# A change to a kernel

A Trainium2 kernel in raw Bass. Each change is traced through the code before it is run; then its result is given, and at the end why.

## The inputs

From the reference program:

~~~python
D_MODEL = 1024
BATCH = 1
SEQ = 1024
DEPTH = 1
GRID_W = 64
CTX_LEN = 256
RWKV_WIDTH = 512
RWKV_HEAD = 64
RWKV_HEADS = RWKV_WIDTH // RWKV_HEAD
DECAY_LORA = 32
AAA_LORA = 32
GATE_LORA = 96
DIFF_WIDTH = D_MODEL - RWKV_WIDTH
DIFF_HEAD = 64
DIFF_HEADS = DIFF_WIDTH // (2 * DIFF_HEAD)
D_FF = 2816
CONV_W = 3
Q_BLOCK = 128
ROPE_THETA = 10000.0
NORM_EPS = 1e-6
LN_X_EPS = 64e-5
SUBLN_EPS = 1e-5
ATTN_SCALE = DIFF_HEAD ** -0.5
RWKV_SPLITS = (RWKV_WIDTH, 2 * RWKV_WIDTH, 3 * RWKV_WIDTH,
               3 * RWKV_WIDTH + DECAY_LORA, 3 * RWKV_WIDTH + DECAY_LORA + AAA_LORA)
RWKV_COLS = 3 * RWKV_WIDTH + DECAY_LORA + AAA_LORA + GATE_LORA
DIFF_QK = DIFF_HEADS * 2 * DIFF_HEAD
DIFF_V = DIFF_HEADS * 2 * DIFF_HEAD
IN_COLS = RWKV_COLS + 2 * DIFF_QK + DIFF_V
DEPTH_2 = 2
N_META = 16
N_MIXERS = 2
N_CONV_LAYERS = (DEPTH_2 + 1) // 2
N_GLA_LAYERS = DEPTH_2 // 2
DN_ALPHA = (2 * DEPTH_2) ** 0.25
DN_BETA = (8 * DEPTH_2) ** -0.25
LN_EPS = 1e-5
RMS_EPS = 1e-6
def setup_inputs(seed=0):
    out = dict(first_inputs(seed))
    for name, value in second_inputs(seed + 1).items():
        if name != "x":
            out[name + "_2"] = value
    return out
def setup_inputs(seed=0):
    import zlib
    import numpy as np
    out = dict(_drawn_inputs(seed))
    spreads = {}
    factors = {'g_pre_mix': 2.872,
     'g_post_mix': 3.077,
     'g_pre_ffn': 2.941,
     'g_post_ffn': 3.453,
     'w2_fwd': 7.788,
     'a0_fwd': 8.0,
     'w2_bwd': 8.0,
     'a0_bwd': 8.0,
     'ln_x_w': 5.985,
     'ln_x_b': 8.0,
     'lam_k1': 3.397,
     'lam_q2': 8.0,
     'subln_w': 4.074,
     'ffn_conv_b': 4.678,
     'conv_b_in_2': 8.0,
     'conv_b_dw_2': 8.0,
     'conv_norm_g_2': 8.0,
     'conv_norm_b_2': 8.0,
     'conv_b_out_2': 3.739,
     'gla_b_a_2': 8.0,
     'gla_norm_g_2': 8.0}
    for name, (base, spread) in spreads.items():
        noise = np.random.default_rng([zlib.crc32(name.encode()), seed]).standard_normal(out[name].shape)
        drawn = base * np.exp(spread * noise) if base else spread * noise
        out[name] = jnp.asarray(drawn.astype(out[name].dtype))
    for name, factor in factors.items():
        out[name] = (out[name] * factor).astype(out[name].dtype)
    return out
~~~

## The kernel

This version passes the check below. Parts that the changes do not touch are left out, as marked.

~~~python
from contextlib import ExitStack
from concourse import mybir
F32 = mybir.dt.float32
I32 = mybir.dt.int32
ALU = mybir.AluOpType
ACT = mybir.ActivationFunctionType
AX = mybir.AxisListType
P = 128
BANK = 512
D = 1024
KD = D // P
SEQ, CTX, META = 1024, 256, 16
RW, HEAD = 512, 64
LORA, GATE = 32, 96
DIFF = 512
RWKV_COLS = 3 * RW + 2 * LORA + GATE
FF = 2816
KF = FF // P
NT = SEQ // P
ALL = CTX + SEQ
DECAY = 0.6065306597126334
LAM_INIT = 0.8 - 0.6
# ... lines 23 to 25 left out
GK, GV = 128, 256
# ... lines 27 to 31 left out
SPANS = ((0, 512), (512, 1024), (1024, 1280))
RSPANS = ((0, CTX), (CTX, CTX + 512), (CTX + 512, ALL))
# ... lines 34 to 36 left out
    def then_inc(self, sem, by):
        return self
class Engine:
    def __init__(self, engine=None):
        self.e, self.covered = engine, {}
    def wait_ge(self, sem, value):
        if self.e is not None and self.covered.get(sem.name, 0) < value:
            self.covered[sem.name] = value
            self.e.wait_ge(sem, value)
    def dma_start(self, out, in_):
        return self.e.dma_start(out, in_) if self.e is not None else Unissued()
    def matmul(self, out, lhsT, rhs, start=True, stop=True):
        if self.e is None:
            return Unissued()
        return self.e.matmul(out, lhsT, rhs, start=start, stop=stop, skip_group_check=True)
    def activation(self, out, in_, func, scale=1.0, bias=0.0, accum=None):
        if self.e is None:
            return Unissued()
        kw = {} if accum is None else {"accum_out": accum}
        return self.e.activation(out, in_, func, bias=bias, scale=scale, **kw)
    def copy(self, out, in_):
        return self.e.tensor_copy(out, in_) if self.e is not None else Unissued()
# ... lines 59 to 62 left out
    def ts(self, out, a, s1, op0, s2=None, op1=None):
        if self.e is None:
            return Unissued()
        if op1 is None:
            return self.e.tensor_scalar(out, a, s1, None, op0)
        return self.e.tensor_scalar(out, a, s1, s2, op0, op1)
    def stt(self, out, a, s, b, op0, op1):
        return self.e.scalar_tensor_tensor(out, a, s, b, op0, op1) if self.e is not None else Unissued()
    def recip(self, out, a):
        return self.e.reciprocal(out, a) if self.e is not None else Unissued()
    def reduce(self, out, a, op, negate=False):
        if self.e is None:
            return Unissued()
        return self.e.tensor_reduce(out, a, AX.X, op, negate=negate)
# ... lines 77 to 80 left out
    def transpose(self, out, in_, ident=None):
        if self.e is None:
            return Unissued()
        return self.e.transpose(out, in_) if ident is None else self.e.transpose(out, in_, ident)
# ... lines 85 to 88 left out
    def select(self, out, in_, pattern, base, mult, op, fill=0.0):
# ... lines 90 to 93 left out
class Signal:
    def __init__(self, sem, by):
        self.sem, self.step, self.n, self.total, self.at = sem, by, 0, 0, {}
        self.numbered = False
    def tick(self, *key):
        self.n += self.step
        if key:
            self.note(*key)
        return self.sem, self.step
# ... lines 103 to 105 left out
    def by(self, *key):
        return self.sem, self.at[key] if self.numbered else self.at.get(key, 0)
    def now(self):
        return self.sem, self.n
    def final(self):
        return self.sem, self.total
# ... lines 112 to 118 left out
        self.turn, self.held, self.taken = -1, [None] * len(self.views), set()
    def take(self, *key):
        self.turn = (self.turn + 1) % len(self.views)
        before, self.held[self.turn] = self.held[self.turn], key
        assert key not in self.taken, key
        self.taken.add(key)
        self.place[key] = self.turn
        return self.views[self.turn], self.ended.get(before, [])
    def view(self, *key):
        return self.views[self.place.get(key, 0)]
    def end(self, key, *signals):
        self.ended[key] = signals
# ... lines 131 to 133 left out
    def take(self, n, **shape):
        n0, self.at = self.at, self.at + n
        assert self.at <= self.cols, (self.at, self.cols)
        return self.view(n0, n, **shape)
    def view(self, at, n, **shape):
        v = self.t[:, at:at + n]
        if shape:
            names = list(shape)
            v = v.rearrange("p (" + " ".join(names) + " rest) -> p " + " ".join(names) + " rest", **shape)
        return v
class Stage:
    def __init__(self, k, name):
        self.t, self.v, self.s, self.g = (k.new_signal(f"{name}_{e}_done") for e in ("tensor", "vector", "scalar", "pool"))
    def ends(self):
        return [x.final() for x in (self.t, self.v, self.s, self.g)]
STAGES = ("opening", "heads", "softmax", "project", "scan", "scanout", "mix", "up", "down", "conformer", "gla")
class Kernel:
    def __init__(self, nc, io, ctx):
        self.nc, self.io, self.ctx = nc, io, ctx
        cols = 53200
        self.sb = Arena(ctx.enter_context(nc.sbuf_tensor("sbuf_all", [P, cols], F32)), cols)
        self.ps = ctx.enter_context(nc.psum_tensor("psum_all", [P, 8 * BANK], F32))
# ... lines 156 to 158 left out
        self.bank = self.slots([self.ps[:, i * BANK:(i + 1) * BANK] for i in range(8)])
    def new_signal(self, name, by=1):
        s = Signal(self.ctx.enter_context(self.nc.semaphore(name)), by)
        self.signals.append(s)
        return s
    def dma(self, name):
        if name not in self.dmas:
            self.dmas[name] = self.new_signal(f"landed_{name}", 16)
        return self.dmas[name]
    def slots(self, views):
        self.rings.append(Slots(views))
        return self.rings[-1]
# ... lines 171 to 175 left out
def load_block(K, sy, key, w, c0, n, k0=0, k=KD):
# ... lines 177 to 182 left out
def open_block(K, eng, key, n, k=KD):
    eng.wait_ge(*K.dma(f"w{K.weights.place[key]}").by(*key))
    return block_view(K.weights.view(*key), n, k)
def open_bank(K, te, *key, ring=None):
    bank, ended = (ring or K.bank).take(*key)
    for s in ended:
        te.wait_ge(*s)
    return bank
def product(te, out, lhs, rhs, kt):
    for k in range(kt):
        done = te.matmul(out, lhs(k), rhs(k), start=k == 0, stop=k == kt - 1)
    return done
def parameter_groups(io):
# ... lines 196 to 210 left out
    last = [("conv_b_in", lines(io["conv_b_in_2"][0]), 24, P)]
# ... lines 212 to 215 left out
    sb, io = K.sb, K.io
    K.w_at = sb.at
    sb.take(3 * SLOT)
    K.weights = K.slots([sb.view(K.w_at + i * SLOT, SLOT) for i in range(3)])
    K.ident, K.ones = sb.take(P), sb.take(P)
    K.zero, K.spare = sb.view(42000, P), sb.view(42200, P * 7, m=7)
    K.staging = [sb.view(40000 + i * P, P) for i in range(7)]
    K.before_at = sb.at
    K.before, K.upto = sb.take(P), sb.take(P)
    K.later_at = sb.at
    K.later, K.from_ = sb.take(P), sb.take(P)
    K.level = {"upper": sb.take(P * 7, m=7), "lower": sb.take(P * 7, m=7)}
    K.heads = sb.take(P)
    K.groups = parameter_groups(io)
    total = sum(n for g in K.groups for _, _, n, _ in g)
    K.par = sb.take(total)
    K.col, K.par_at, K.group_at, at = {}, {}, [], 0
    for g in K.groups:
        K.group_at.append(at)
        for name, _, n, _ in g:
# ... lines 236 to 238 left out
    K.silu_c = sb.take(16).rearrange("p (k two) -> p k two", two=2)
    K.mod, K.modc = sb.take(48), sb.take(16)
    K.gs1, K.gs1c = sb.take(KD), sb.take(KD)
    K.hT_at = sb.at
    K.hT = sb.take(KD * ALL, k=KD)
    raw_at = 26200
    assert sb.at <= raw_at
    K.raw = sb.view(raw_at, 3 * 4 * D).rearrange("p (g i d) -> p g i d", g=3, i=4)
    K.raw_stat, K.raw_junk = sb.view(38500, 10), sb.view(38520, D)
    K.mod_row = [sb.view(43200 + i * 512, 512) for i in range(2)]
    K.silu_wide = sb.view(44300, KD * 32, k=KD)
    K.pick = sb.view(44560, 2)
    x = io["x"][0].rearrange("(i p) d -> p i d", p=P)
    cx = io["ctx"][0].rearrange("(i p) d -> p i d", p=P)
    K.row_groups = [(cx, 0, 2, 0), (x, 0, 4, CTX), (x, 4, 4, CTX + 512)]
# ... lines 254 to 260 left out
    for out, step, mult, op in ((K.before, 1, -1, ALU.is_gt), (K.upto, 1, -1, ALU.is_ge), (K.later, -1, 1, ALU.is_gt),
                                (K.from_, -1, 1, ALU.is_ge)):
# ... lines 263 to 289 left out
    for _, ap, rows, width in K.groups[g]:
        eng.dma_start(K.staging[g][n:n + rows, 0:width], ap).then_inc(*got.tick())
        n += rows
def opening_scalar(K, se):
    O = K.opening
    load_params(K, se, 0)
    for g, (src, i0, n, _) in enumerate(K.row_groups):
# ... lines 297 to 304 left out
    for g, (_, _, n, _) in enumerate(K.row_groups):
        s0 = s
        for i in range(n):
            se.wait_ge(*K.dma(f"rows{g}").final())
            se.wait_ge(*O.s.now())
            se.activation(K.raw_junk, K.raw[:, g, i, :], ACT.Square,
                          accum=K.raw_stat[:, s:s + 1]).then_inc(*O.s.tick("squares", g))
# ... lines 312 to 314 left out
    for g, (_, _, n, col) in enumerate(K.row_groups):
# ... lines 316 to 323 left out
        for a, b, scale, shift in ((CTX, ALL, K.gs1, K.mod), (0, CTX, K.gs1c, K.modc)):
            x = K.hT[:, j, a:b]
            se.activation(x, x, ACT.Identity, scale=scale[:, j:j + 1], bias=shift[:, j:j + 1]).then_inc(*O.s.tick("first_norm", j, a))
def opening_vector(K, ve):
    O = K.opening
    V = O.v
# ... lines 330 to 363 left out
        for to, n in ((K.mod, 0), (K.modc, 1)):
            ve.tt(to[:, cols], b2[:, :, n], K.col["b_mod"][:, cols], ALU.add).then_inc(*V.tick())
        K.bank.end(("mod_turned", block), V.now())
    def turned(g):
        _, _, n, col = K.row_groups[g]
        for j in range(0, KD, 2):
            key = ("rows", g, j)
            ve.wait_ge(*O.t.by(*key))
            ve.copy(K.hT[:, j, col:col + n * P], K.bank.view(*key)[:, 0:n * P]).then_inc(*V.tick("turned", j))
            K.bank.end(key, V.now())
# ... lines 374 to 390 left out
    ve.stt(K.gs1, K.mod[:, 8:16], 1.0, K.col["g_pre_mix"], ALU.add, ALU.mult).then_inc(*V.tick())
    ve.stt(K.gs1c, K.modc[:, 8:16], 1.0, K.col["g_pre_mix"], ALU.add, ALU.mult).then_inc(*V.tick("mod_ready"))
    ve.wait_ge(*V.now())
    for j in range(0, KD, 2):
        for a, b, scale, shift in ((CTX, ALL, K.gs1, K.mod), (0, CTX, K.gs1c, K.modc)):
            x = K.hT[:, j, a:b]
            ve.ts(x, x, scale[:, j:j + 1], ALU.mult, shift[:, j:j + 1], ALU.add).then_inc(*V.tick("first_norm", j, a))
def opening_tensor(K, te):
    O = K.opening
    def params(g):
        n = K.group_at[g + 1] - K.group_at[g]
        te.wait_ge(*K.dma(f"params{g}").final())
        te.wait_ge(*O.g.by("ident"))
        bank = open_bank(K, te, "params", g)
        te.transpose(bank[:, 0:n], K.staging[g][0:n, :], K.ident[0:n, 0:n]).then_inc(*O.t.tick("params", g))
    def modulation(block):
        w = open_block(K, te, ("mod", block), 512)
        bank = open_bank(K, te, "mod", block)
# ... lines 409 to 415 left out
        bank = open_bank(K, te, "mod_turned", block)
# ... lines 417 to 419 left out
    def rows(g):
        n = K.row_groups[g][2]
        te.wait_ge(*O.v.by("rows", g))
        for j in range(KD):
            bank = open_bank(K, te, "rows", g, j)
            for i in range(n):
                done = te.transpose(bank[:, i * P:(i + 1) * P], K.raw[:, g, i, j * P:(j + 1) * P], K.ident)
# ... lines 427 to 447 left out
WORK = [(h, i) for h in range(4) for i in range(NT)]
ROPES = [("q", 0, i) for i in range(4)] + [("k", CTX, i) for i in range(4)]
def attention_memory(K):
    sb = K.sb
    K.yd_at = sb.at
    K.ydT = sb.take(4 * SEQ, h=4)
    K.q, K.k = sb.take(4 * SEQ, h=4), sb.take(4 * ALL, h=4)
    K.v = sb.take(10 * DIFF, i=10)
    at = sb.at
    K.cos, K.sin = sb.take(SEQ), sb.take(SEQ)
# ... lines 458 to 472 stand in the diff
    name, first, h = ROPES[n]
    x = (K.q if name == "q" else K.k)[:, h, first + half * 512:first + (half + 1) * 512]
    return x, K.rot[half], slice(half * 512, (half + 1) * 512)
def heads_tensor(K, te):
    H, hT = K.heads_, K.hT
    te.wait_ge(*K.opening.g.final())
    def rows(k, a, b):
        te.wait_ge(*(K.opening.s if k % 2 else K.opening.v).by("first_norm", k, CTX))
        return hT[:, k, CTX + a:CTX + b]
    w = open_block(K, te, ("q",), 512)
    for j in range(4):
        for s, (a, b) in enumerate(SPANS[:2]):
            bank = open_bank(K, te, "q", j, s)
            product(te, bank, lambda k: w[:, k, j * P:(j + 1) * P], lambda k: rows(k, a, b),
                    KD).then_inc(*H.t.tick("q", j, s))
    K.weights.end(("q",), H.t.now())
    for e in (K.opening.v, K.opening.s):
        te.wait_ge(*e.final())
    w = open_block(K, te, ("k",), 512)
    for j in range(4):
        for s, (a, b) in enumerate(SPANS):
            bank = open_bank(K, te, "k", j, s)
            product(te, bank[:, 0:b - a], lambda k: w[:, k, j * P:(j + 1) * P], lambda k: hT[:, k, a:b],
# ... lines 496 to 498 left out
    for i in range(10):
        bank = open_bank(K, te, "v", i)
        product(te, bank, lambda k: hT[:, k, i * P:(i + 1) * P], lambda k: w[:, k, :], KD).then_inc(*H.t.tick("v", i))
    K.weights.end(("v",), H.t.now())
def heads_scalar(K, se):
    H = K.heads_
    for s in K.opening.ends():
        se.wait_ge(*s)
    for name, to in (("rope_cos", K.cos), ("rope_sin", K.sin)):
        se.dma_start(to, K.io[name]).then_inc(*K.dma("rope").tick())
    def turned(n):
        for half in range(2):
            x, rot, _ = rope_views(K, n, half)
            if n >= 4:
                se.wait_ge(*H.v.by("k", n - 4))
            se.wait_ge(*H.s.by("qk", n))
            if n:
                se.wait_ge(*H.v.by("rope", n - 1, half))
            for at in range(0, P, 64):
                se.activation(rot[at:at + 32, :], x[at + 32:at + 64, :], ACT.Copy, scale=-1.0).then_inc(*H.s.tick())
                se.activation(rot[at + 32:at + 64, :], x[at:at + 32, :], ACT.Copy).then_inc(*H.s.tick("rope", n, half))
    for j in range(4):
        for s in range(2):
            se.wait_ge(*H.t.by("q", j, s))
            se.activation(K.q[:, j, s * 512:(s + 1) * 512], K.bank.view("q", j, s), ACT.Copy,
                          scale=HEAD ** -0.5).then_inc(*H.s.tick("qk", j))
            K.bank.end(("q", j, s), H.s.now())
    for j in range(4):
        a, b = SPANS[1]
        se.wait_ge(*H.t.by("k", j, 1))
        se.activation(K.k[:, j, a:b], K.bank.view("k", j, 1), ACT.Copy).then_inc(*H.s.tick("qk", 4 + j))
        K.bank.end(("k", j, 1), H.s.now())
        turned(j)
    for i in range(10):
        se.wait_ge(*H.t.by("v", i))
        se.activation(K.v[:, i, :], K.bank.view("v", i), ACT.Copy).then_inc(*H.s.tick())
# ... lines 535 to 537 left out
def heads_vector(K, ve):
    H = K.heads_
    for s in K.opening.ends():
        ve.wait_ge(*s)
    def rope(n):
        ve.wait_ge(*K.dma("rope").final())
# ... lines 544 to 550 left out
    for j in range(4):
        for s in (0, 2):
            a, b = SPANS[s]
            ve.wait_ge(*H.t.by("k", j, s))
            ve.copy(K.k[:, j, a:b], K.bank.view("k", j, s)[:, 0:b - a]).then_inc(*H.v.tick("k", j))
            K.bank.end(("k", j, s), H.v.now())
        rope(j)
    for j in range(4):
        rope(4 + j)
# ... lines 560 to 565 stand in the diff
        te.wait_ge(*s)
    def scores(n):
        h, i = WORK[n]
# ... lines 569 to 616 stand in the diff
    for s in K.heads_.ends():
        ve.wait_ge(*s)
    lam, prod, neg_lam = K.lam, K.lam[:, 0:2], K.lam[:, 4:5]
    pair = lambda n: K.par[:, K.par_at[n]:K.par_at[n] + 2]
    ve.tt(prod, pair("lam_q1"), pair("lam_k1"), ALU.mult).then_inc(*V.tick("lam_products"))
    def negative_lam():
        ve.wait_ge(*A.s.by("lam_exp"))
# ... lines 624 to 657 stand in the diff
        ve.ts(ssq, ssq, 1.0 / P, ALU.mult, 1e-5, ALU.add).then_inc(*V.tick("mean_square", h))
    def head_rows(h, g):
        ssq = K.ssq[:, h * NT:(h + 1) * NT]
        if g == 0:
            ve.wait_ge(*A.s.by("root", h))
            ve.recip(ssq, ssq).then_inc(*V.tick())
            ve.wait_ge(*V.now())
        for i in range(4 * g, 4 * g + 4):
            o = K.o_rows[:, h, i, :]
# ... lines 667 to 692 stand in the diff
    for g in range(2):
        head_out(3, g)
def softmax_scalar(K, se):
    A = K.softmax
    S = A.s
# ... lines 698 to 747 stand in the diff
PROJECTED = [(part, j) for part in (2, 0, 1) for j in range(4)]
LOWRANK = (("lconv", 0, 2 * LORA), ("gconv", 2 * LORA, GATE))
FIRST_SPAN = {"lconv": 0, "gconv": 1}
def project_memory(K):
    sb = K.sb
    K.vht = sb.take(20 * 256, i=20, j=4)
    K.wa, K.gl = sb.take(ALL), sb.take(SEQ)
    K.rkv = sb.take(8 * ALL, j=4, w=2)
    K.rk_pair = [K.rkv[:, 0], K.rkv[:, 1]]
    K.rwkv_keep = sb.at - 4 * ALL
    K.vfeats = K.rkv[:, 2:4].rearrange("p j w t -> p (j w) t")
    K.raws = K.slots([sb.take(ALL + 3) for _ in range(2)])
    at = K.rwkv_keep + 4 * ALL + 3 * LANE
    K.chunk_mask = [sb.view(at + 256 * d, 256) for d in range(2)]
    K.half_level = [sb.view(at + 512 + 384 * d, 384, m=6) for d in range(2)]
    K.reset = sb.view(K.before_at, 256)
    K.half_ident, K.minus_ident = sb.view(K.later_at, 64), sb.view(K.later_at + 64, 64)
    K.mod_acc = sb.view(at - 512, 512)
    K.rw_blocks = K.slots([K.weights.views[1], K.weights.views[0]])
    K.mod_blocks = K.slots(K.weights.views[2:3])
# ... lines 768 to 775 stand in the diff
        for c0 in range(0, 20, 8):
            bank = open_bank(K, te, "values", j, c0)
            for c in range(c0, min(c0 + 8, 20)):
                for rows in HALVES:
                    done = te.matmul(bank[rows, (c - c0) * 64:(c - c0 + 1) * 64], K.vfeats[rows, j, c * 64:(c + 1) * 64],
                                     K.half_ident[rows, :])
            done.then_inc(*J.t.tick("values", j, c0))
    def mod_sum(block):
        te.wait_ge(*J.v.by("mod_products", block))
        bank = open_bank(K, te, "mod_sum", block)
        for j in range(4):
# ... lines 787 to 797 stand in the diff
            w = open_project_block(K, te, ("rw", part), RW)
        for s, (a, b) in enumerate(RSPANS):
            bank = open_bank(K, te, "rw", part, j, s)
            product(te, bank[:, 0:b - a], lambda k: w[:, k, j * P:(j + 1) * P], lambda k: hT[:, k, a:b],
                    KD).then_inc(*J.t.tick("rw", part, j, s))
        if j == 3:
# ... lines 804 to 808 left out
def raw_columns(s):
    a, b = RSPANS[s]
    return slice((1, CTX + 2, CTX + 2 + 512)[s], (1, CTX + 2, CTX + 2 + 512)[s] + b - a)
def project_scalar(K, se):
    J = K.project
    for s in (*K.softmax.ends(), K.dma("spill_yd").final()):
        se.wait_ge(*s)
    def raw_rows(m, *key):
# ... lines 817 to 819 left out
        for s, (a, b) in list(enumerate(RSPANS))[FIRST_SPAN.get(key[0], 0):]:
            se.wait_ge(*J.t.by(*key, s))
            se.activation(raw[0:m, raw_columns(s)], K.bank.view(*key, s)[0:m, 0:b - a],
                          ACT.Copy).then_inc(*J.s.tick("raw", *key))
            K.bank.end((*key, s), J.s.now())
    def turn_values(j):
        for c0 in range(0, 20, 8):
            n = min(8, 20 - c0)
            se.wait_ge(*J.t.by("values", j, c0))
            se.activation(K.vht[:, c0:c0 + n, j, :], K.bank.view("values", j, c0)[:, 0:n * 64].rearrange("p (n f) -> p n f", f=64),
                          ACT.Copy).then_inc(*J.s.tick())
            K.bank.end(("values", j, c0), J.s.now())
    se.wait_ge(*J.g.by("pads"))
    for name, _, m in LOWRANK:
        raw_rows(m, name)
    for n, (part, j) in enumerate(PROJECTED):
        raw_rows(P, "rw", part, j)
        if n == 1:
            se.wait_ge(*J.v.by("lowrank", "gconv"))
# ... lines 839 to 843 left out
def project_vector(K, ve):
    J = K.project
    for s in (*K.softmax.ends(), K.dma("spill_yd").final()):
        ve.wait_ge(*s)
    def conv(dst, raw, taps, m, with_ctx, *key):
        pieces = ([(1, CTX, 0)] if with_ctx else []) + [(CTX + 2, SEQ, CTX if with_ctx else 0)]
        for at, n, to in pieces:
            out = dst[0:m, to:to + n]
            ve.wait_ge(*J.v.now())
            ve.ts(out, raw[0:m, at:at + n], taps[1], ALU.mult).then_inc(*J.v.tick())
            ve.wait_ge(*J.v.now())
            ve.stt(out, raw[0:m, at - 1:at - 1 + n], taps[0], out, ALU.mult, ALU.add).then_inc(*J.v.tick())
            ve.wait_ge(*J.v.now())
            ve.stt(out, raw[0:m, at + 1:at + 1 + n], taps[2], out, ALU.mult, ALU.add).then_inc(*J.v.tick(*key))
    def mod_products(block):
# ... lines 859 to 862 left out
        for k in range(KD):
            ck = K.silu_c[:, k, 0:1]
            ve.wait_ge(*J.v.now())
            if k == 0:
                ve.ts(K.mod_acc, w[:, k, :], ck, ALU.mult).then_inc(*J.v.tick())
            else:
                ve.stt(K.mod_acc, w[:, k, :], ck, K.mod_acc, ALU.mult, ALU.add).then_inc(*J.v.tick("mod_products", block))
# ... lines 870 to 875 left out
    for name, _, m in LOWRANK:
# ... lines 877 to 880 left out
    for n, (part, j) in enumerate(PROJECTED):
# ... lines 882 to 900 left out
        for h, rows in enumerate(HALVES):
# ... lines 902 to 911 left out
    for h, rows in enumerate(HALVES):
# ... lines 913 to 958 left out
NC, C = 20, 64
GROUPS = [(s, n) for s in range(len(STREAMS)) for n in range(5)]
SCAN_LEVELS = range(1, 6)
# ... lines 962 to 970 left out
def scan_steps():
# ... lines 972 to 994 left out
        for part in range(5):
# ... lines 996 to 1016 left out
    for gi in groups:
# ... lines 1018 to 1027 left out
        for li in SCAN_LEVELS:
            last = li == SCAN_LEVELS[-1]
# ... lines 1030 to 1037 left out
        for ci in range(4):
            first, last = first_chunk(gi, ci), last_chunk(gi, ci)
# ... lines 1040 to 1053 left out
def scan_orders():
    steps, hop = scan_steps(), {"t": 300, "v": 100, "s": 100}
    waiting, followers = {name: len(set(step[2])) for name, step in steps.items()}, {name: [] for name in steps}
    for name, (_, _, after) in steps.items():
# ... lines 1058 to 1068 left out
        e, ns, _ = steps[name]
        end = PACE * (4 * name[1] + name[2]) if name[0] == "pass" else PACE * 4 * len(GROUPS)
        due[name] = min([end, *(due[x] - hop[e] for x in followers[name])]) - ns
    ends, taken, turn_user = {}, [], {}
    free, orders, ready = {"t": 0, "v": 0, "s": 0}, {"t": [], "v": [], "s": []}, {"t": [], "v": [], "s": []}
# ... lines 1074 to 1105 left out
        end = ends[name] = free[e] = start + steps[name][1]
# ... lines 1107 to 1119 left out
    sb = K.sb
    sb.at = K.w_at
    K.yacc = sb.take(16 * 256, i=16, j=4)
    K.kk = sb.take(ALL)
    K.lora = sb.take(2 * RW, d=2)
    K.g2 = sb.take(RW)
    K.state = [sb.take(C) for _ in range(2)]
    K.kept, K.used = sb.take(C), [sb.take(C) for _ in range(2)]
    K.bonus = sb.take(16 * 4, i=16)
    K.omka, K.rkh = sb.take(4), sb.take(4)
    K.key_norm = sb.take(20)
    K.gains = [sb.take(3 * NC) for _ in range(2)]
    K.turn_level = [[sb.take(4 * C, u=4) for _ in SCAN_LEVELS] for _ in range(2)]
# ... lines 1133 to 1140 left out
    sb.at = K.hT_at
    K.work = [sb.take(ALL) for _ in range(4)]
    K.factors = [factor_memory()]
    assert sb.at <= K.hT_at + KD * ALL
    sb.at = K.rwkv_keep
    K.factors.append(factor_memory())
    big = lambda: sb.take(1024)
    K.lanes = [lane_memory(big, big, lambda: sb.take(512)) for _ in range(3)]
    sb.at += 2 * 256 + 2 * 384
    K.lanes.append(lane_memory(lambda: split[0], lambda: split[1], lambda: sb.take(512)))
    K.first_inverse = [K.level["lower"][:, 2 * d:2 * d + 2, :].rearrange("p m (u x) -> p (m u) x", u=2) for d in range(2)]
    K.scan_bank = K.slots([K.ps[:, i * BANK:(i + 1) * BANK] for i in range(4)])
    K.scan_bank.ended = K.bank.ended
    K.used_bank, K.state_bank = K.ps[:, 4 * BANK:4 * BANK + C], K.ps[:, 5 * BANK:5 * BANK + C]
    K.out_bank = K.slots([K.ps[:, i * BANK:i * BANK + 4 * C] for i in (6, 7)])
    K.order = scan_orders()
# ... lines 1157 to 1171 left out
def scan_tensor(K, te):
    N = K.scan
    T, V, S = N.t, N.v, N.s
# ... lines 1175 to 1177 left out
        K.scan_bank.held[n] = K.bank.held[n]
    def open_scan(*key):
        return open_bank(K, te, *key, ring=K.scan_bank)
    for kind, *at in K.order["t"]:
# ... lines 1182 to 1254 left out
        elif kind == "level_de":
# ... lines 1256 to 1258 left out
            turn, old = K.turn_level[d][li - 1], K.first_inverse[d] if li == 1 else g["E"]
# ... lines 1260 to 1322 left out
    T, V, S, G = N.t, N.v, N.s, N.g
# ... lines 1324 to 1512 left out
def scan_scalar(K, se):
    N = K.scan
    T, V, S = N.t, N.v, N.s
# ... lines 1516 to 1518 left out
    for kind, *at in K.order["s"]:
# ... lines 1520 to 1532 left out
        elif kind == "gate_out":
# ... lines 1534 to 1536 left out
            dst, bias = ((aa, "a0") if lo else (lw, "w0"))
# ... lines 1538 to 1541 left out
            se.activation(dst[:, a:b], K.scan_bank.view("gates", s, lo, n)[:, 0:b - a], ACT.Sigmoid,
                          bias=K.col[f"{bias}_{'bwd' if d else 'fwd'}"][:, j:j + 1]).then_inc(*S.tick("gate_out", s, lo, n))
# ... lines 1544 to 1574 left out
        elif kind == "de_out":
            gi, li = at
            to = "D" if li < SCAN_LEVELS[-1] else "E"
# ... lines 1578 to 1591 left out
        elif kind == "kept":
# ... lines 1593 to 1596 left out
            se.activation(K.kept, K.state[ci % 2], ACT.Copy,
                          scale=K.gains[s % 2][:, 2 * NC + n:2 * NC + n + 1]).then_inc(*S.tick("kept", gi, ci))
# ... lines 1599 to 1607 left out
        for turn in side:
            ge.copy(turn, K.half_ident.unsqueeze(1).broadcast_to([P, 4, C])).then_inc(*K.scan.g.tick("turn_levels"))
def scan_sync(K, sy):
    V = K.scan.v
# ... lines 1612 to 1616 left out
    sb = K.sb
    sb.at = K.hT_at
    K.yrT = sb.take(4 * SEQ, j=4)
    at = K.rwkv_keep + 200
    sb.at = at + 8192
    K.lnw, K.lnb = sb.take(256), sb.take(256)
    stat = sb.take(128)
    K.y_mean, K.y_var = stat[:, 0:64], stat[:, 64:128]
    K.bv = sb.take(4096, i=16, j=4)
    K.mix_gain = sb.take(KD)
    K.y_sq = sb.t[:, at:at + 4096].rearrange("p (g f) -> p g f", f=HEAD)
# ... lines 1628 to 1762 left out
def mix_tensor(K, te):
# ... lines 1764 to 1766 left out
    def turn(g, a, b):
# ... lines 1768 to 1797 left out
    def turned(g):
        for j in range(0, KD, 2):
            ve.wait_ge(*M.t.by("h2", g, j))
            ve.ts(K.h2T[:, j, g * 512:(g + 1) * 512], K.bank.view("h2", g, j), K.gs2[:, j:j + 1], ALU.mult,
                  sh2[:, j:j + 1], ALU.add).then_inc(*V.tick())
            K.bank.end(("h2", g, j), V.now())
# ... lines 1804 to 1835 left out
def mix_scalar(K, se):
# ... lines 1837 to 1849 left out
    def turned(g):
        se.wait_ge(*M.v.by("gs2"))
        for j in range(1, KD, 2):
            se.wait_ge(*M.t.by("h2", g, j))
            se.activation(K.h2T[:, j, g * 512:(g + 1) * 512], K.bank.view("h2", g, j), ACT.Identity,
                          scale=K.gs2[:, j:j + 1], bias=sh2[:, j:j + 1]).then_inc(*S.tick())
            K.bank.end(("h2", g, j), S.now())
    for i in range(NT):
        for n in range(2):
            se.wait_ge(*M.v.by("out", i, n))
            se.wait_ge(*S.now())
            se.activation(K.mix_junk, y[:, i, n * 512:(n + 1) * 512], ACT.Square,
                          accum=K.mix_ssq[:, n * NT + i:n * NT + i + 1]).then_inc(*S.tick("squares", i))
# ... lines 1863 to 1885 left out
UPS = [(blk, half) for blk in range(KF // 2) for half in range(2)]
# ... lines 1887 to 1966 left out
def up_vector(K, ve):
# ... lines 1968 to 2039 left out
    last = len(UPS) - 1
# ... lines 2041 to 2049 left out
def up_sync(K, sy):
    w_up = K.io["w_up"][0]
    for blk in range(KF // 2):
# ... lines 2053 to 2056 left out
        for gate in range(2):
            c0 = gate * FF + blk * 256
# ... lines 2059 to 2071 left out
def turn_hc(K, te, i, ring=None):
# ... lines 2073 to 2078 left out
    for half in range(2):
        bank = open_bank(K, te, "hc", i, half, ring=ring)
        for j in range(4):
            c0 = (4 * half + j) * P
# ... lines 2083 to 2134 left out
    def turned(i):
        m, col = (META, 0) if i < 0 else (P, META + i * P)
        ve.wait_ge(*W.t.by("hc", i, 0))
        if i >= 0:
            ve.wait_ge(*W.t.by("down", i, 1))
        ve.copy(K.hcT[:, 0:4, col:col + m],
                hc_bank(K, i, 0)[:, 0:4 * m].rearrange("p (k t) -> p k t", k=4)).then_inc(*V.tick("hc_out", i))
        K.bank.end(("hc", i, 0), V.now())
# ... lines 2143 to 2162 left out
def down_scalar(K, se):
# ... lines 2164 to 2167 left out
    def squares(i, n):
        se.wait_ge(*W.v.by("down", i, n))
        se.wait_ge(*S.now())
        se.activation(K.down_junk, y[:, i, n * 512:(n + 1) * 512], ACT.Square,
                      accum=K.down_ssq[:, n * NT + i:n * NT + i + 1]).then_inc(*S.tick("squares", i, n))
    def turned(i):
        m, col = (META, 0) if i < 0 else (P, META + i * P)
        se.wait_ge(*W.t.by("hc", i, 1))
        se.activation(K.hcT[:, 4:8, col:col + m],
                      hc_bank(K, i, 1)[:, 0:4 * m].rearrange("p (k t) -> p k t", k=4), ACT.Copy).then_inc(*S.tick("hc_out", i))
        K.bank.end(("hc", i, 1), S.now())
# ... lines 2179 to 2249 left out
def load_glu(K, sy, j):
# ... lines 2251 to 2255 left out
    for part in range(2):
        c0 = (1 - part) * D + j * P
# ... lines 2258 to 2266 left out
def turn_h1(K, te, i):
# ... lines 2268 to 2271 left out
    for half in range(2):
        bank = open_bank(K, te, "h1", i, half, ring=h1_ring(K, i))
        for j in range(4):
            c0 = (4 * half + j) * P
# ... lines 2276 to 2387 left out
def conformer_vector(K, ve):
# ... lines 2389 to 2452 left out
    def scale(n):
# ... lines 2454 to 2468 left out
    def turned(i):
        cols, m = (slice(0, META), META) if i == NT else (slice(META + i * P, META + (i + 1) * P), P)
        ve.wait_ge(*C.t.by("h1", i, 0))
        ve.copy(K.h1T[:, 0:4, cols],
                h1_ring(K, i).view("h1", i, 0)[:, 0:4 * m].rearrange("p (k t) -> p k t", k=4)).then_inc(*V.tick("h1_out", i))
        h1_ring(K, i).end(("h1", i, 0), V.now())
# ... lines 2475 to 2513 left out
def conformer_scalar(K, se):
# ... lines 2515 to 2533 left out
    def z_gate(j):
        for s, (a, b) in enumerate(SP2):
            se.wait_ge(*T.by("z", j, s))
            se.activation(K.zs[:, j, a:b], K.conf_banks.view("z", j, s)[:, 0:b - a], ACT.Silu,
                          bias=b_in[:, 16 + j:17 + j]).then_inc(*S.tick())
# ... lines 2539 to 2583 left out
    def turned(at):
        i = OUT_TILES[at]
        cols, m = row_tile(i)
        se.wait_ge(*T.by("h1", i, 1))
        if at == 0:
            se.wait_ge(*T.by("h_done"))
        se.activation(K.h1T[:, 4:8, cols], h1_ring(K, i).view("h1", i, 1)[:, 0:4 * m].rearrange("p (k t) -> p k t", k=4),
                      ACT.Copy).then_inc(*S.tick("h1_out", i))
        h1_ring(K, i).end(("h1", i, 1), S.now())
        K.conf_rows.end((i,), T.by("h1", i, 1), *([] if i == NT else [K.dma(f"spill_h1_{i % 3}").by(i)]))
        if at + 3 <= NT:
            load(OUT_TILES[at + 3])
# ... lines 2596 to 3208 left out
def kernel(**inputs):
# ... lines 3210 to 3216 left out
    for name, a in given.items():
        arrays[f"in_{name}"] = a
        io[name] = nc.dram_tensor(f"in_{name}", a.shape, mybir.dt.from_np(a.dtype), kind="ExternalInput").ap()
    io["out"] = nc.dram_tensor("out_y", (1, SEQ, D), F32, kind="ExternalOutput").ap()
# ... lines 3221 to 3223 left out
~~~

## The check

Each version is built for the chip and then run in the instruction-level simulator with its race detector on. The run must end, and the outputs must be finite and agree with the reference within bounds. A version can fail by a data race, a semaphore race, a deadlock, NaN or inf, wrong values, a read of memory that it has not written, or a refusal by the build. The simulator fills memory that was never written with NaN and refuses most reads of bytes that still belong to an earlier tile.

## Change 1, to the kernel above

~~~diff
--- before.py
+++ after.py
@@ -458,15 +458,16 @@
     K.rot = [sb.take(BANK), sb.take(BANK)]
     sb.at = at
     K.lam = sb.take(8)
-    K.pbuf = [[sb.take(ALL) for m in range(2)] for _ in range(2)]
-    K.pT = [sb.take(ALL) for _ in range(2)]
-    K.stats = sb.take(16)
+    K.p0, K.p1 = [sb.take(ALL) for _ in range(3)], [sb.take(ALL) for _ in range(2)]
+    K.pT = sb.take(ALL)
+    K.stats = sb.take(4 * 16)
     K.ssq = sb.take(32)
     K.sq_junk = sb.take(P)
     K.o_rows = K.ydT.rearrange("p h (i e) -> p h i e", e=P)
-    K.small = K.slots([K.ps[:, i * BANK:(i + 1) * BANK] for i in (6, 7)])
-    K.scores = [K.ps[:, 0:ALL], K.ps[:, 3 * BANK:3 * BANK + ALL]]
-    K.score_done = [K.new_signal(f"softmax_score{m}_done") for m in range(2)]
+    K.scores = [K.ps[:, 0:ALL], K.ps[:, ALL:2 * ALL]]
+    K.turn_bank = {0: K.ps[:, 6 * BANK:7 * BANK], 4: K.ps[:, 7 * BANK:8 * BANK], 8: K.ps[:, 5 * BANK:5 * BANK + 256]}
+    K.weigh_bank = K.ps[:, 5 * BANK + 256:5 * BANK + 384]
+    K.score_done = K.new_signal("softmax_score_done")
     K.yd_dram = K.nc.dram_tensor("yd_spill", (P, 4, SEQ), F32).ap()
     sb.at = K.yd_at
 def rope_views(K, n, half):
@@ -560,6 +561,10 @@
 def heads_sync(K, sy):
     for n, name in enumerate("qkv"):
         load_block(K, sy, (name,), K.io["w_in"][0], RWKV_COLS + n * DIFF, DIFF)
+SCORES = {"D": (1, 0, 256), "A": (0, 0, 512), "E": (1, 256, 768), "B": (0, 512, 1024), "F": (1, 768, ALL), "C": (0, 1024, ALL)}
+TOPS = (("A", 0, 0, 512, 3), ("E", 1, 0, 768, 1), ("F", 1, 768, ALL, 2), ("C", 0, 512, ALL, 4))
+def softmax_stats(K, n):
+    return K.stats[:, 16 * (n % 4):16 * (n % 4) + 16]
 def softmax_tensor(K, te):
     A, pT, v = K.softmax, K.pT, K.v
     for s in K.heads_.ends():
@@ -569,48 +574,57 @@
         if n:
             te.wait_ge(*A.s.by("exp", n - 1, 0))
             te.wait_ge(*A.s.by("exp", n - 1, 1))
-        for a, b in SPANS:
-            for m in range(2):
-                rows = slice(m * HEAD, (m + 1) * HEAD)
-                done = te.matmul(K.scores[m][:, a:b], K.q[rows, h, i * P:(i + 1) * P], K.k[rows, h, a:b])
-                if b == ALL:
-                    done.then_inc(*K.score_done[m].tick("score", n))
-    def turns(n, g):
-        w = min(4, 10 - g)
+        for part, (m, a, b) in SCORES.items():
+            rows = slice(m * HEAD, (m + 1) * HEAD)
+            if part == "C":
+                te.wait_ge(*K.score_done.by(n, "D"))
+            te.matmul(K.scores[m][:, a:b], K.q[rows, h, i * P:(i + 1) * P],
+                      K.k[rows, h, a:b]).then_inc(*K.score_done.tick(n, part))
+    def turns(n):
         te.wait_ge(*A.v.by("combined", n))
-        bank = open_bank(K, te, "turns", n, g, ring=K.small)
-        for kk in range(w):
-            done = te.transpose(bank[:, kk * P:(kk + 1) * P], K.pbuf[n % 2][0][:, (g + kk) * P:(g + kk + 1) * P], K.ident)
-        done.then_inc(*A.t.tick("turns", n, g))
+        for g, bank in K.turn_bank.items():
+            w = min(4, 10 - g)
+            if n:
+                te.wait_ge(*A.s.by("turned", n - 1, g))
+            for kk in range(w):
+                done = te.transpose(bank[:, kk * P:(kk + 1) * P], K.p0[n % 3][:, (g + kk) * P:(g + kk + 1) * P], K.ident)
+            done.then_inc(*A.t.tick("turns", n, g))
     def weigh(n):
         h, i = WORK[n]
-        te.wait_ge(*A.s.by("turned", n, 4))
-        te.wait_ge(*A.v.by("turned", n, 8))
-        bank = open_bank(K, te, "weigh", n, ring=K.small)
-        product(te, bank[:, 0:P], lambda kk: pT[n % 2][:, kk * P:(kk + 1) * P], lambda kk: v[:, kk, h * P:(h + 1) * P],
+        te.wait_ge(*(A.s.by("weighed", n - 1) if n else A.s.by("lam_exp")))
+        te.wait_ge(*A.s.by("turned", n, 8))
+        product(te, K.weigh_bank, lambda kk: pT[:, kk * P:(kk + 1) * P], lambda kk: v[:, kk, h * P:(h + 1) * P],
                 10).then_inc(*A.t.tick("weigh", n))
-    def turn_out(h, g):
-        te.wait_ge(*A.v.by("normed", h, g))
-        bank = open_bank(K, te, "yd", h, g, ring=K.small)
-        for i in range(4):
-            done = te.transpose(bank[:, i * P:(i + 1) * P], K.o_rows[:, h, 4 * g + i, :], K.ident)
-        done.then_inc(*A.t.tick("yd", h, g))
-    for n in range(len(WORK) + 2):
-        if n < len(WORK):
+    last = len(WORK) - 1
+    for n in range(last + 3):
+        if n <= last:
             scores(n)
         if n == 0:
             te.wait_ge(*A.v.by("lam_products"))
-            bank = open_bank(K, te, "lam", ring=K.small)
-            te.matmul(bank[:, 0:2], K.ones, K.lam[:, 0:2]).then_inc(*A.t.tick("lam"))
-        if 0 < n <= len(WORK):
-            for g in (0, 4, 8):
-                turns(n - 1, g)
+            te.matmul(K.weigh_bank[:, 0:2], K.ones, K.lam[:, 0:2]).then_inc(*A.t.tick("lam"))
+        if n > 2:
+            weigh(n - 3)
         if n > 1:
-            weigh(n - 2)
-        if n >= 12 and n % 8 in (4, 5):
-            turn_out(n // 8 - 1, n % 8 - 4)
-    for g in range(2):
-        turn_out(3, g)
+            turns(n - 2)
+        if n == last + 1:
+            te.wait_ge(*A.s.by("exp", last, 0))
+            te.wait_ge(*A.s.by("exp", last, 1))
+            K.bank.turn = -1
+            for x in range(5):
+                turn_head(K, te, *divmod(x, 2))
+def turn_head(K, te, h, g):
+    A = K.softmax
+    te.wait_ge(*A.v.by("normed", h, g))
+    bank = open_bank(K, te, "yd", h, g)
+    for i in range(4):
+        done = te.transpose(bank[:, i * P:(i + 1) * P], K.o_rows[:, h, 4 * g + i, :], K.ident)
+    done.then_inc(*A.t.tick("yd", h, g))
+def last_weigh(K, te):
+    A, n = K.softmax, len(WORK) - 1
+    te.wait_ge(*A.s.by("weighed", n - 1))
+    te.wait_ge(*A.s.by("turned", n, 8))
+    product(te, K.weigh_bank, lambda kk: K.pT[:, kk * P:(kk + 1) * P], lambda kk: K.v[:, kk, 3 * P:4 * P],
+            10).then_inc(*A.t.tick("weigh", n))
 def softmax_vector(K, ve):
     A = K.softmax
     V = A.v
@@ -624,34 +638,25 @@
         ve.tt(neg_lam, lam[:, 3:4], lam[:, 2:3], ALU.subtract).then_inc(*V.tick())
         ve.wait_ge(*V.now())
         ve.ts(neg_lam, neg_lam, -LAM_INIT, ALU.add).then_inc(*V.tick())
+    def tops(n):
+        s_ = softmax_stats(K, n)
+        for part, m, a, b, col in TOPS:
+            ve.wait_ge(*K.score_done.by(n, part))
+            ve.reduce(s_[:, col:col + 1], K.scores[m][:, a:b], ALU.max).then_inc(*V.tick())
+            if col % 2 == 0:
+                ve.wait_ge(*V.now())
+                ve.reduce(s_[:, 5 + m:6 + m], s_[:, col - 1:col + 1], ALU.max, negate=True).then_inc(*V.tick("top", n, m))
+    def combine(n):
+        s_ = softmax_stats(K, n)
+        ve.wait_ge(*A.s.by("exp", n, 0))
+        ve.wait_ge(*A.s.by("exp", n, 1))
+        if n >= 4:
+            ve.wait_ge(*A.s.by("weighed", n - 4))
+        ve.recip(s_[:, 9:11], s_[:, 7:9]).then_inc(*V.tick())
         ve.wait_ge(*V.now())
-    def top(n, m):
-        s_ = K.stats[:, 8 * (n % 2):8 * (n % 2) + 8]
-        ve.wait_ge(*K.score_done[m].by("score", n))
-        if n >= 2:
-            ve.wait_ge(*A.s.by("exp", n - 2, m))
+        ve.stt(s_[:, 11:12], s_[:, 10:11], neg_lam, s_[:, 7:8], ALU.mult, ALU.mult).then_inc(*V.tick())
         ve.wait_ge(*V.now())
-        ve.reduce(s_[:, m:m + 1], K.scores[m], ALU.max, negate=True).then_inc(*V.tick("top", n, m))
-    def combine(n):
-        par = n % 2
-        s_ = K.stats[:, 8 * par:8 * par + 8]
-        ve.wait_ge(*A.s.by("exp", n, 1))
-        if n >= 2:
-            ve.wait_ge(*A.s.by("weighed", n - 2))
-        ve.recip(s_[:, 4:6], s_[:, 2:4]).then_inc(*V.tick())
-        ve.wait_ge(*V.now())
-        ve.stt(s_[:, 6:7], s_[:, 5:6], neg_lam, s_[:, 2:3], ALU.mult, ALU.mult).then_inc(*V.tick())
-        ve.wait_ge(*V.now())
-        p0, p1 = K.pbuf[par]
-        ve.stt(p0, p1, s_[:, 6:7], p0, ALU.mult, ALU.add).then_inc(*V.tick("combined", n))
-    def turned(n, g):
-        w = min(4, 10 - g)
-        ve.wait_ge(*A.t.by("turns", n, g))
-        if n >= 2:
-            ve.wait_ge(*A.t.by("weigh", n - 2))
-        ve.copy(K.pT[n % 2][:, g * P:(g + w) * P],
-                K.small.view("turns", n, g)[:, 0:w * P]).then_inc(*V.tick("turned", n, g))
-        K.small.end(("turns", n, g), V.now())
+        ve.stt(K.p0[n % 3], K.p1[n % 2], s_[:, 11:12], K.p0[n % 3], ALU.mult, ALU.add).then_inc(*V.tick("combined", n))
     def head_mean(h):
         ssq = K.ssq[:, h * NT:(h + 1) * NT]
         ve.wait_ge(*A.s.by("squared", 8 * h + 7))
@@ -667,26 +672,24 @@
             ve.ts(o, o, ssq[:, i:i + 1], ALU.mult).then_inc(*V.tick("normed", h, g))
     def head_out(h, g):
         ve.wait_ge(*A.t.by("yd", h, g))
-        ve.ts(K.q[:, h, g * 512:(g + 1) * 512], K.small.view("yd", h, g), K.col["subln_w"], ALU.mult, 1.0 - LAM_INIT,
+        ve.ts(K.q[:, h, g * 512:(g + 1) * 512], K.bank.view("yd", h, g), K.col["subln_w"], ALU.mult, 1.0 - LAM_INIT,
               ALU.mult).then_inc(*V.tick())
-        K.small.end(("yd", h, g), V.now())
+        K.bank.end(("yd", h, g), V.now())
     for n in range(len(WORK) + 1):
-        h, step = n // 8 - 1, n % 8
+        h, step = (n - 12) // 8, (n - 12) % 8
+        if n < len(WORK):
+            tops(n)
         if n == 1:
             negative_lam()
+            ve.wait_ge(*V.now())
         if n:
             combine(n - 1)
-        if h >= 0 and step in (5, 6):
-            head_out(h, step - 5)
-        if n < len(WORK):
-            top(n, 0)
-            top(n, 1)
-        if n:
-            turned(n - 1, 8)
-        if h >= 0 and step == 2:
+        if h >= 0 and step == 0:
             head_mean(h)
-        if h >= 0 and step in (3, 4):
-            head_rows(h, step - 3)
+        if h >= 0 and step in (1, 2):
+            head_rows(h, step - 1)
+    for x in range(6):
+        head_out(*divmod(x, 2))
     head_mean(3)
     for g in range(2):
         head_rows(3, g)
@@ -698,50 +701,48 @@
     for s in K.heads_.ends():
         se.wait_ge(*s)
     se.wait_ge(*A.t.by("lam"))
-    se.activation(K.lam[:, 2:4], K.small.view("lam")[:, 0:2], ACT.Exp).then_inc(*S.tick("lam_exp"))
-    K.small.end(("lam",), S.now())
+    se.activation(K.lam[:, 2:4], K.weigh_bank[:, 0:2], ACT.Exp).then_inc(*S.tick("lam_exp"))
     def exp(n, m):
-        par = n % 2
-        s_ = K.stats[:, 8 * par:8 * par + 8]
+        s_ = softmax_stats(K, n)
         se.wait_ge(*A.v.by("top", n, m))
-        if n >= 2:
+        if m == 0 and n >= 3:
+            se.wait_ge(*A.t.by("turns", n - 3, 8))
+        if m == 1 and n >= 2:
             se.wait_ge(*A.v.by("combined", n - 2))
-            se.wait_ge(*A.t.by("turns", n - 2, 8))
-        se.activation(K.pbuf[par][m], K.scores[m], ACT.Exp, bias=s_[:, m:m + 1],
-                      accum=s_[:, 2 + m:3 + m]).then_inc(*S.tick("exp", n, m))
-    def turned(n, g):
-        se.wait_ge(*A.t.by("turns", n, g))
-        if n >= 2:
-            se.wait_ge(*A.t.by("weigh", n - 2))
-        se.activation(K.pT[n % 2][:, g * P:(g + 4) * P], K.small.view("turns", n, g), ACT.Copy).then_inc(*S.tick("turned", n, g))
-        K.small.end(("turns", n, g), S.now())
+        to = K.p1[n % 2] if m else K.p0[n % 3]
+        se.activation(to, K.scores[m], ACT.Exp, bias=s_[:, 5 + m:6 + m], accum=s_[:, 7 + m:8 + m]).then_inc(*S.tick("exp", n, m))
+    def turned(n):
+        if n:
+            se.wait_ge(*A.t.by("weigh", n - 1))
+        for g, bank in K.turn_bank.items():
+            w = min(4, 10 - g)
+            se.wait_ge(*A.t.by("turns", n, g))
+            se.activation(K.pT[:, g * P:(g + w) * P], bank, ACT.Copy).then_inc(*S.tick("turned", n, g))
     def weighed(n):
         h, i = WORK[n]
-        s_ = K.stats[:, 8 * (n % 2):8 * (n % 2) + 8]
         o = K.o_rows[:, h, i, :]
         se.wait_ge(*A.t.by("weigh", n))
-        se.activation(o, K.small.view("weigh", n)[:, 0:P], ACT.Copy, scale=s_[:, 4:5]).then_inc(*S.tick("weighed", n))
-        K.small.end(("weigh", n), S.now())
+        if n + 1 < len(WORK):
+            se.wait_ge(*A.t.by("turns", n + 1, 8))
+        se.activation(o, K.weigh_bank, ACT.Copy, scale=softmax_stats(K, n)[:, 9:10]).then_inc(*S.tick("weighed", n))
         se.wait_ge(*S.now())
         se.activation(K.sq_junk, o, ACT.Square, accum=K.ssq[:, h * NT + i:h * NT + i + 1]).then_inc(*S.tick("squared", n))
     def head_root(h):
         ssq = K.ssq[:, h * NT:(h + 1) * NT]
         se.wait_ge(*A.v.by("mean_square", h))
         se.activation(ssq, ssq, ACT.Sqrt).then_inc(*S.tick("root", h))
-    for n in range(len(WORK) + 2):
-        if 0 < n <= len(WORK):
-            turned(n - 1, 0)
-            turned(n - 1, 4)
+    for n in range(len(WORK) + 4):
+        if 3 <= n < len(WORK) + 3:
+            turned(n - 3)
+        if n >= 4:
+            weighed(n - 4)
         if n < len(WORK):
+            exp(n, 1)
             exp(n, 0)
-            exp(n, 1)
-        if n > 1:
-            weighed(n - 2)
-        if n >= 10 and n % 8 == 2:
-            head_root(n // 8 - 1)
+        if n >= 12 and n % 8 == 4 and n < len(WORK) + 1:
+            head_root(n // 8 - 1 if n < 36 else 3)
     head_root(3)
-    for s in (A.t.final(), A.v.final()):
-        se.wait_ge(*s)
+    se.wait_ge(*A.v.final())
     se.dma_start(K.yd_dram, K.q).then_inc(*K.dma("spill_yd").tick())
 LANE = 2560
 HALVES = (slice(0, HEAD), slice(HEAD, P))
@@ -768,8 +769,6 @@
     K.rk_dram = K.nc.dram_tensor("rk_spill", (P, 2, 2, ALL), F32).ap()
 def project_tensor(K, te):
     J, hT = K.project, K.hT
-    for s in (*K.softmax.ends(), K.dma("spill_yd").final()):
-        te.wait_ge(*s)
     def turn_values(j):
         te.wait_ge(*J.v.by("conv", 2, j))
         te.wait_ge(*J.g.by("constants"))
@@ -787,11 +786,23 @@
             done = te.matmul(bank[:, j:j + 1], K.mod_acc[:, j * P:(j + 1) * P], K.ones[:, 0:1])
         done.then_inc(*J.t.tick("mod_sum", block))
     w = open_project_block(K, te, ("lowrank",), 2 * LORA + GATE)
-    for name, c0, m in LOWRANK:
-        for s, (a, b) in list(enumerate(RSPANS))[FIRST_SPAN[name]:]:
-            bank = open_bank(K, te, name, s)
-            product(te, bank[0:m, 0:b - a], lambda k: w[:, k, c0:c0 + m], lambda k: hT[:, k, a:b],
-                    KD).then_inc(*J.t.tick(name, s))
+    def low_rank(name, s):
+        _, c0, m = next(x for x in LOWRANK if x[0] == name)
+        a, b = RSPANS[s]
+        bank = open_bank(K, te, name, s)
+        product(te, bank[0:m, 0:b - a], lambda k: w[:, k, c0:c0 + m], lambda k: hT[:, k, a:b],
+                KD).then_inc(*J.t.tick(name, s))
+    K.bank.turn = -1
+    turn_head(K, te, 2, 1)
+    low_rank("lconv", 0)
+    last_weigh(K, te)
+    low_rank("lconv", 1)
+    for g in range(2):
+        turn_head(K, te, 3, g)
+    te.wait_ge(*K.softmax.s.final())
+    low_rank("lconv", 2)
+    for s in (1, 2):
+        low_rank("gconv", s)
     K.rw_blocks.end(("lowrank",), J.t.now())
     for n, (part, j) in enumerate(PROJECTED):
         if j == 0:
~~~

### Trace

1. Hunks in diff order.
 - attention_memory: `K.p0` (3 buffers), `K.p1` (2), one `K.pT`, four 16-column stats sets; `K.small` goes; scores move to PSUM columns 0:1280 and 1280:2560; `turn_bank` in banks 6, 7 and 5 (0:256); `weigh_bank` in bank 5 (256:384); one `score_done`.
 - `SCORES`, `TOPS`, `softmax_stats`: tables.
 - softmax_tensor: six scores per trip, `weigh(n-3)` before `turns(n-2)`, five `turn_head` at n=32, `last_weigh` defined.
 - softmax_vector: split maxima, `combine`, heads' outputs after the loop.
 - softmax_scalar: all turning copies, exp order 1 then 0, tail to trip 35.
 - project_tensor: opening waits go; `low_rank` interleaved with the softmax tail.

2. Space. Old buffers were 6*1280+16 = 7696 columns, new ones 6*1280+64 = 7744: growth 48 columns, 192 bytes a partition. If `yd_at` is at most 26200, then 26200 + 18432 (ydT, q, k, v) + 8 + 7744 + 32 + 128 = 52544, below 53200. The sum holds if nothing unseen lies between.

3. Score banks. D goes to 1280:1536 (upper bank 2), A to bank 0, E to 1536:2048 (bank 3), B to bank 1, F to bank 4, C to 1024:1280 (lower bank 2). No matmul crosses a bank. D and C use different row halves, so different row tiles, in one bank; `te.wait_ge(*K.score_done.by(n, "D"))` separates them. Each is a single start matmul, so C's clearing of bits in bank 2 harms no sum. The next D follows `exp(n-1)` of both m, which follow both tops.

4. Is bank 2 otherwise exclusive? The E maximum reads `K.scores[1][:, 0:768]`, columns 1280:2048, after E only, while C later writes lower bank 2. Nothing orders C after that read. Also `exp(n,1)` may read upper bank 2 while the C maximum reads 512:1280, including lower bank 2. The bytes are disjoint, so no datum is lost by an ordinary overlap. The Trainium skill's PSUM page says two engines in one bank and quadrant at once collide, reads included. In likely timing E's maximum ends while B and F (1024 more columns) still run ahead of C, exp reads its bank-2 part first, and the C maximum reads bank 1 first. Simultaneous cycles are thus unlikely but not excluded by a semaphore. This stays open as a risk.

5. Maxima. A writes col 3, E col 1, F col 2, C col 4. At F, `s_[:, 1:3]` reduces to col 6 for m=1; at C, `s_[:, 3:5]` to col 5 for m=0; `ve.wait_ge(*V.now())` precedes both. exp reads `5 + m` and accumulates in `7 + m`; combine reads 7:9 and writes 9:11 and 11. Columns agree.

6. Stats reuse. Set n%4 returns at n+4. Columns 5,6 of n-4 were read by exp(n-4), which combine(n-4) awaited earlier on Vector. exp(n,1) awaits `combined(n-2)` before overwriting 8, and exp(n,0) follows it on Scalar. Column 9 is guarded by `A.s.by("weighed", n - 4)`. Closed.

7. p buffers. exp(3,0) rewrites p0[0]; `A.t.by("turns", n - 3, 8)` covers the transposes of n=0. exp(2,1) rewrites p1[0] after combined(0). pT: turned(n) waits weigh(n-1), and weigh(n) waits turned(n,8), the last of three copies on strict-FIFO Scalar. All 1280 columns are written (512+512+256) before the read.

8. Bank 5. turns(n) overwrites 0:256 after turned(n-1,8). weigh(n) waits weighed(n-1) and turned(n,8), so neither Scalar read overlaps it. weighed(n) waits turns(n+1,8), so it does not read during that write. The lam matmul is read by lam_exp; turns(0) follows combined(0), which follows negative_lam and so lam_exp. weigh(0) waits lam_exp. The ten-matmul sum has no other start inside it, since Tensor issues it whole.

9. lam on Vector. The wait that followed the last `neg_lam` write now follows `negative_lam()` in the loop at n==1, before combine(0). Closed.

10. Cycle test, middle trip n=10. Tensor: scores(10) needs exp(9); weigh(7) needs turned(7), Scalar trip 10, which needs weigh(6) and turns(7), both Tensor trip 9; turns(8) needs combined(8), Vector trip 9, needing exp(8) and weighed(4). Scalar exp(10,0) needs turns(7). All point backwards. First trips: turns(0) at n=2, weigh(0) at n=3, where Scalar's trip 3 turns 0. Consistent.

11. Heads. At n=12 head_mean(0) needs squared(7), done in Scalar trip 11; head_root(0) follows exp(12) and needs mean_square(0), Vector trip 12. Rows come at 13 and 14. Heads 1 and 2 are at 20 and 28. Trip 36 does not occur, and `head_root(3)` after the loop serves head 3 once.

12. Tail. Tensor runs n=0..33: turns to 31, weigh to 30. At n=32 the two exp(31) waits free banks 0..4 before five `turn_head` calls; `turn = -1` makes them exactly banks 0..4. In project, banks 0..7 go to yd(2,1), lconv 0, lconv 1, yd(3,0), yd(3,1), lconv 2, gconv 1, gconv 2. Banks 0..4 wait for head_out of the earlier yd keys; 5..7 come after `te.wait_ge(*K.softmax.s.final())`, when all turning and weighing reads are finished. Safe.

13. Can the tail stall? Vector's head_out(2,1) needs yd(2,1), Tensor's first project job. last_weigh needs weighed(30) and turned(31), Scalar trip 34, needing weigh(30) and turns(31), Tensor trip 33. Then weighed(31), mean_square(3), root(3), normed(3,g), yd(3,g), head_out(3,g), A.v.final, spill. Scalar's last tick follows no wait on lconv 2. No cycle, unless the lowrank load awaits the end of softmax; its lines are left out.

14. Removed waits in project_tensor. Tensor writes no SBUF; up to the low-rank products it reads hT, weights, ident, o_rows, pT and v. Printed Scalar and Vector project work still waits `softmax.ends()`, whose t total counts the late ticks. The pool's lines are left out. `A.t.final()` removed from Scalar: A.v.final implies the last yd, so K.q is complete before the spill. head_out's writes to K.q come after combine(31), hence after every score.

15. Weighing. Byte ordering, stage tails and semaphore counts close; each semaphore has one incrementing engine. The riskiest access is the E maximum beside C in bank 2, with exp(n,1) beside the C maximum: disjoint bytes, separated by timing rather than by a wait. A pass is forecast, since no byte is raced; `te.wait_ge(*K.score_done.by(n, "D"))` closes the row-tile pair. If it fails, a bank conflict there is the likeliest first fault.

Verdict before the run: it passes the check (chance of passing: 60 in 100).

### Result

The version failed with a data race.

~~~text
PsumBankConflict: PSUM bank conflict (core 0): DVE READ(psum_all) and the earlier PE WRITE(psum_all) both use PSUM bank 2, partitions 0-31, and nothing orders them: the earlier instruction is PE instruction #381 and engine DVE is only synchronized with PE instructions through #378.
Prior Instruction I-870 :  PE Matmult wait:S[softmax_score_done]>=1 out=[dt.float32@psum_all_set+1024:[[4096, 128], [1, 256]]] in=[dt.float32@sbuf_all_set+35177:[[53200, 64], [1, 256]], dt.float32@sbuf_all_set+30057:[[53200, 64], [1, 128]]] start_tensor_calc=True stop_tensor_calc=True tile_size=(64, 128) tile_position=(0, 0)  update:S[softmax_score_done]++1
Current Instruction I-15476 : DVE TensorReduce wait:S[softmax_score_done]>=3 out=[dt.float32@sbuf_all_set+52082:[[53200, 128], [1, 1]]] in=[dt.float32@psum_all_set+1280:[[4096, 128], [1, 768]]] op=AluOpType.max axis=AxisListType.X negate=False  update:S[softmax_vector_done]++1
~~~

## Trying a fix

Step 4 left this open: PE #381 is C at 1024, the DVE reader is E's maximum at 1280, synchronized only through #378, count 3. Issuing C before E, and taking its maximum first, orders this pair and step 4's `exp(n, 1)` pairs without removing the overlap.

~~~diff
--- before.py
+++ after.py
@@ -562,6 +562,6 @@
     for n, name in enumerate("qkv"):
         load_block(K, sy, (name,), K.io["w_in"][0], RWKV_COLS + n * DIFF, DIFF)
-SCORES = {"D": (1, 0, 256), "A": (0, 0, 512), "E": (1, 256, 768), "B": (0, 512, 1024), "F": (1, 768, ALL), "C": (0, 1024, ALL)}
-TOPS = (("A", 0, 0, 512, 3), ("E", 1, 0, 768, 1), ("F", 1, 768, ALL, 2), ("C", 0, 512, ALL, 4))
+SCORES = {"D": (1, 0, 256), "A": (0, 0, 512), "C": (0, 1024, ALL), "E": (1, 256, 768), "F": (1, 768, ALL), "B": (0, 512, 1024)}
+TOPS = (("C", 0, 1024, ALL, 3), ("E", 1, 0, 768, 1), ("F", 1, 768, ALL, 2), ("B", 0, 0, 1024, 4))
 def softmax_stats(K, n):
     return K.stats[:, 16 * (n % 4):16 * (n % 4) + 16]
~~~

E's count now includes C, so every bank 2 write precedes E's maximum. The m=1 `top` follows both bank 2 maxima, so `exp(n, 1)` reads banks 2 to 4 while only banks 0 and 1 can still be written or reduced. Columns 3 and 4 still meet before column 5, and all 1280 scores remain covered. Space and tick totals stay unchanged. The main risk is a hidden fault in the softmax tail or the left-out lowrank load. Chance of passing: 80 in 100.

The patched version passed the check.

The pass confirms that the new order removes the reported conflict and shows no second fault. The patched version was not run on a chip. The patch cures the fault, though "without removing the overlap" is too broad: A's columns are now reduced with B's, after all six matmuls, while the maxima of C, E and F can still run beside later ones. "Only banks 0 and 1" holds for score banks alone: `weigh(n - 3)` and `turns(n - 2)` can still write banks 5 to 7.

## Why change 1 failed

The Trainium skill's PSUM page and the message give the rule: two engines sharing a bank and quadrant need an ordering, whatever the columns. Before the change the maps lay at `0:ALL` and `3 * BANK:3 * BANK + ALL`, sharing no bank. On a chip the page measures `PSUM_COLLISION` even at disjoint columns, and mostly wrong data for colliding readers; whether these accesses meet in one cycle there was not tried.

The trace in hindsight. Step 4 found the exact pair: "Nothing orders C after that read." It then left it "open as a risk" because likely timing kept the accesses apart, and step 15 forecast a pass "since no byte is raced". A race detector asks for an order, not for a likely separation in time, and step 4 itself had cited the page's rule on banks.

Step 4's "no datum is lost by an ordinary overlap" settles nothing here: the page counts accesses at disjoint columns as collisions too, and a colliding reader need not share a byte with the writer to be at risk.

Step 4's second pair, `exp(n,1)` beside the C maximum, was real and unordered, and `exp(n,1)` was unordered with C's write too. The patched version has neither. Step 3's bank numbers hold, and they were enough to show which scores share bank 2.

To carry over. When a change packs two ranges into one PSUM bank, check that any two accesses by different engines to one 32-partition quadrant of that bank, reads against reads included, are ordered by a wait or a chain of waits, and likewise, by a wait or an explicit drain, two TensorE writes from different row tiles of one tiling mode; disjoint columns and likely timing do not close it.
